# A change to a kernel

A Trainium2 kernel in Tile. Each change is traced through the code before it is run; then its result is given, and at the end why.

## The inputs

From the reference program:

~~~python
D_MODEL = 1024
BATCH = 1
SEQ = 256
DEPTH = 1
MEM_LEN = 256
DA_HEADS = 8
DA_DK = D_MODEL // (2 * DA_HEADS)
DA_DV = 2 * DA_DK
Q_BLOCK = 128
RET_HEADS = 4
RET_DV = D_MODEL // RET_HEADS
RET_DK = RET_DV // 2
RET_CHUNK = 128
MEM_HEADS = 4
MEM_DH = D_MODEL // MEM_HEADS
N_BRANCH = 3
BRANCH_W = D_MODEL
N_GROUPS = 4
EXPERTS_PER_GROUP = 4
N_EXPERTS = N_GROUPS * EXPERTS_PER_GROUP
EXPERT_TOPK = 2
D_FF_EXPERT = D_MODEL // 2
DEEPNORM_ALPHA = (2.0 * DEPTH) ** 0.25
DEEPNORM_BETA = (8.0 * DEPTH) ** -0.25
EPS = 1e-5
SPLIT_SIZES = (DA_HEADS * 2 * DA_DK, DA_HEADS * 2 * DA_DK, DA_HEADS * DA_DV,
               RET_HEADS * RET_DK, RET_HEADS * RET_DK, RET_HEADS * RET_DV, RET_HEADS * RET_DV,
               MEM_HEADS * MEM_DH, N_BRANCH * D_MODEL)
SPLIT_POINTS = tuple(int(v) for v in np.cumsum(SPLIT_SIZES)[:-1])
IN_WIDTH = int(sum(SPLIT_SIZES))
VALUE_SLOTS = (2, 5)
_first_inputs = first_inputs
_narrow_inputs = first_inputs
DEPTH_2 = 2
BLOCK = 128
def setup_inputs(seed=0):
    out = dict(first_inputs(seed))
    for name, value in second_inputs(seed + 1).items():
        if name != "x":
            out[name + "_2"] = value
    return out
def setup_inputs(seed=0):
    import zlib
    import numpy as np
    out = dict(_drawn_inputs(seed))
    spreads = {}
    factors = {}
    for name, (base, spread) in spreads.items():
        noise = np.random.default_rng([zlib.crc32(name.encode()), seed]).standard_normal(out[name].shape)
        drawn = base * np.exp(spread * noise) if base else spread * noise
        out[name] = __import__('jax').numpy.asarray(drawn.astype(out[name].dtype))
    for name, factor in factors.items():
        out[name] = (out[name] * factor).astype(out[name].dtype)
    return out
~~~

## The kernel

This version passes the check below. Parts that the changes do not touch are left out, as marked.

~~~python
import math
import numpy as np
import concourse.bass as bass
from concourse import mybir
F32 = mybir.dt.float32
F32R = mybir.dt.float32r
I32 = mybir.dt.int32
ALU = mybir.AluOpType
AF = mybir.ActivationFunctionType
AX = mybir.AxisListType.X
D = 1024
T = 256
KT = 8
# ... lines 14 to 16 left out
LAM_INIT = 0.8 - 0.6 * math.exp(-0.3 * 0)
BIG = 1e30
CAP = 128
N_RING = 8
N_HL = 4
N_B = 10
N_S = 9
COLS = {}
# ... lines 25 to 31 stand in the diff
ROWS = {n: i for i, n in enumerate(("ln1", "ln2", "n00", "n01", "n10", "n11", "sg"))}
SROW = {"b_r": (0, 20), "sink": (20, 28), "lam": (28, 284)}
def shape_tables():
    i = np.arange(128)
    ident = np.eye(128, dtype=np.float32)
    triu = (i[:, None] < i[None, :]).astype(np.float32)
    ones = np.ones((128, 128), np.float32)
    iota = np.broadcast_to(i[None, :], (128, 128)).astype(np.float32)
    dec = np.broadcast_to(8.0 - np.arange(8)[None, :], (128, 8)).astype(np.float32)
    basic = np.concatenate([ident, triu, ones, iota, dec], 1)
# ... lines 42 to 47 left out
    lg = np.log(1.0 - 2.0 ** (-5.0 - np.arange(4)))
# ... lines 49 to 52 left out
    for tt in range(2):
# ... lines 54 to 56 left out
    band = np.zeros((2, 128, 4, 256), np.float64)
# ... lines 58 to 63 left out
    band = band.transpose(1, 0, 2, 3).reshape(128, 2048).astype(np.float32)
    return {"t_basic": basic, "t_da": da, "t_ret": ret, "t_gqa": gqa, "t_band": band}
def layout(v):
    def feat(a, n):
        return np.asarray(a).reshape(n, 128).T
# ... lines 69 to 72 left out
    o["memT"] = xt(v["mem"])
    o["x"] = np.asarray(v["x"]).reshape(256, 1024)
    lg, lb = np.asarray(v["ln_g_2"]), np.asarray(v["ln_b_2"])
# ... lines 76 to 82 stand in the diff
    o["srow"] = np.concatenate([np.asarray(a).reshape(1, -1) for a in (
        v["b_rg"], v["b_re"], v["ev_sink_2"], v["da_lambda"])], 1)
    o["w_r1"] = np.concatenate([np.asarray(v["w_rg"])[0], np.asarray(v["w_re"])[0]], 1)
# ... lines 86 to 88 left out
    for n, name, shape in (
            ("w_in", "w_in", (1024, 10240)), ("w_mem_kv", "w_mem_kv", (1024, 2048)),
            ("w_branch", "w_branch", (3, 1024, 1024)), ("w_o", "w_o", (1024, 1024)),
            ("w1", "w1", (16, 1024, 512)), ("w3", "w3", (16, 1024, 512)), ("w2", "w2", (16, 512, 1024)),
            ("ada_w", "ada_w_2", (2, 1024, 6144)), ("ada_b", "ada_b_2", (2, 6144)),
            ("ev_w_in", "ev_w_in_2", (1024, 1280)), ("ev_pool_w", "ev_pool_w_2", (4, 128, 128)),
# ... lines 95 to 101 left out
def body(tc, I, out, stop=None):
    nc = tc.nc
    V, A, P, G = nc.vector, nc.scalar, nc.tensor, nc.gpsimd
    PS = bass.MemoryType.PSUM
    ring = tc.tile_pool(name="ring", bufs=N_RING)
    hlp = tc.tile_pool(name="hl", bufs=N_HL)
    con = tc.tile_pool(name="con", bufs=1)
    bp = tc.tile_pool(name="big", bufs=N_B)
    sp = tc.tile_pool(name="small", bufs=N_S)
    tp = tc.tile_pool(name="tiny", bufs=2)
    pp = tc.tile_pool(name="psum", bufs=2, space=PS)
    import contextlib
    with contextlib.ExitStack() as st:
        ring, hlp, con, bp, sp, tp, pp = [st.enter_context(p) for p in (ring, hlp, con, bp, sp, tp, pp)]
        def big(shape, dt=F32, name="b"):
            return bp.tile([128] + shape, dt, name=name, tag="B")
        def sm(shape, dt=F32, name="s"):
            return sp.tile([128] + shape, dt, name=name, tag="S")
        def tiny(shape, name, dt=F32, bufs=2):
            return tp.tile([128] + shape, dt, name=name, tag=name, bufs=bufs)
        def ps(shape, tag, dt=F32, parts=128):
            return pp.tile([parts] + shape, dt, name="ps_" + tag, tag=tag, bufs={"acc": 4, "y": 2, "m": 2}[tag])
# ... lines 124 to 127 left out
        def split(src, shape):
            h = hlp.tile([128] + shape, F32R, name="h", tag="h")
            l = hlp.tile([128] + shape, F32R, name="l", tag="l")
            A.copy(h, src)
            V.tensor_tensor(l, src, h.bitcast(F32), op=ALU.subtract)
            return h, l
        def mm3(o, ah, al, bh, bl, first, last):
            P.matmul(o, ah, bh, start=first, stop=False)
            P.matmul(o, ah, bl, start=False, stop=False)
            P.matmul(o, al, bh, start=False, stop=last)
        def dense_f_pair(raw, xh, xl, view=None):
            o = ps([2, 256], "acc")
# ... lines 140 to 152 left out
        def w_cols(w, c0, n=256):
            return w[:, c0:c0 + n].rearrange("(k p) n -> p k n", p=128)
        def dense_f(w, c0, n, xh, xl, evac):
# ... lines 156 to 194 stand in the diff
                b = ps([4, 128], "m")
                for j in range(4):
# ... lines 197 to 226 stand in the diff
        w_in = I["w_in"]
        def keep_f(dst, half=False):
            def ev(i, o):
                if i % 2:
                    A.copy(dst[:, 2 * i:2 * i + 2], o)
                else:
                    V.tensor_copy(dst[:, 2 * i:2 * i + 2], o)
            return ev
        def keep_t(dst):
            def ev(c, tt, o):
                if tt:
                    A.copy(dst[:, tt, c * 512:(c + 1) * 512], o)
                else:
                    V.tensor_copy(dst[:, tt, c * 512:(c + 1) * 512], o)
            return ev
        mk = big([8, 256], name="mk")
# ... lines 243 to 255 stand in the diff
        lp = con.tile([128, 2, 64], F32, name="lp")
        V.tensor_tensor(lp, lv[:, :, 0], lv[:, :, 1], op=ALU.mult)
        ls = con.tile([128, 2], F32, name="ls")
        V.tensor_reduce(ls, lp, op=ALU.add, axis=AX)
# ... lines 260 to 266 left out
        V.tensor_scalar(cth, cth, 0.5, 0.5, op0=ALU.mult, op1=ALU.add)
# ... lines 268 to 270 left out
        yh, yl = big([8, 256], F32R, "yh"), big([8, 256], F32R, "yl")
        sc = 256 ** -0.5
# ... lines 273 to 308 left out
        def gate_branch(n, yh, yl, first):
            for i in range(4):
                th = sm([2, 256], name="th")
                raw = ld(w_cols(w_in, 7168 + n * 1024 + i * 256), [8, 256])
                o = dense_f_pair(raw, xh, xl)
                for j in range(2):
                    f = n * 8 + 2 * i + j
                    A.activation(th[:, j], o[:, j], AF.Tanh, bias=hbg[:, f:f + 1], scale=0.5)
                raw = ld(w_cols(I["w_branch"][n], i * 256), [8, 256])
                o = dense_f_pair(raw, yh, yl)
                m = merged[:, 2 * i:2 * i + 2]
                if first:
                    V.scalar_tensor_tensor(m, th, 1.0, o, op0=ALU.add, op1=ALU.mult)
                else:
                    V.scalar_tensor_tensor(th, th, 1.0, o, op0=ALU.add, op1=ALU.mult)
                    V.tensor_tensor(m, m, th, op=ALU.add)
        gate_branch(2, yh, yl, True)
# ... lines 326 to 360 stand in the diff
            vh = slice(h * 128, (h + 1) * 128)
            P.matmul(o[:, 0], aT[:, 256:384], dv_[:, 0, vh], start=True, stop=True)
# ... lines 363 to 387 left out
        yh, yl = big([8, 256], F32R, "yh"), big([8, 256], F32R, "yl")
        for h in range(4):
# ... lines 390 to 414 left out
            for j in range(2):
                f = 2 * h + j
                A.activation(y[:, j], zt[:, j], AF.Identity, bias=col("gn_b")[:, f:f + 1], scale=col("gn_g")[:, f:f + 1])
            fs = slice(2 * h, 2 * h + 2)
            V.scalar_tensor_tensor(y, y, 0.5, rg[:, fs], op0=ALU.mult, op1=ALU.mult)
# ... lines 420 to 429 stand in the diff
                for kk in range(2):
                    raw = ld(I["ada_w"][l, kk * 512:(kk + 1) * 512, c0:c0 + 512]
                             .rearrange("(k p) n -> p k n", p=128), [4, 512])
                    for j in range(4):
# ... lines 434 to 452 stand in the diff
            A.activation(gh[:, fs], merged[:, fs], AF.Copy, scale=0.5)
            V.scalar_tensor_tensor(gl[:, fs], merged[:, fs], 0.5, gh[:, fs].bitcast(F32), op0=ALU.mult, op1=ALU.subtract)
# ... lines 455 to 469 stand in the diff
            mx = tiny([2], name + "m")
            V.tensor_reduce(mx, vals, op=ALU.max, axis=AX)
# ... lines 472 to 532 left out
        def route_top2(tT, wr):
            o = logits(tT, wr, 8)
            lg = tiny([2, 8], "lg2", bufs=1)
            V.tensor_copy(lg, o)
            o1, v1 = first_max(lg, 8, "t1")
            V.scalar_tensor_tensor(lg, o1, -BIG, lg, op0=ALU.mult, op1=ALU.add)
            o2, v2 = first_max(lg, 8, "t2")
            V.tensor_tensor(v2, v2, v1, op=ALU.subtract)
            e2 = tiny([2], "e2", bufs=1)
            A.activation(e2, v2, AF.Exp)
            den = tiny([2], "den", bufs=1)
            V.tensor_scalar(den, e2, 1.0, None, op0=ALU.add)
            V.reciprocal(den, den)
            V.tensor_tensor(e2, e2, den, op=ALU.mult)
            comb, mask = tiny([2, 8], "comb", bufs=1), tiny([2, 8], "mask", bufs=1)
            V.tensor_tensor(mask, o1, o2, op=ALU.add)
            V.tensor_tensor(o1, o1, bc(den, 8), op=ALU.mult)
# ... lines 550 to 556 stand in the diff
            P.matmul(rk[:, 1], ones, mask[:, 0], start=True, stop=False)
            P.matmul(rk[:, 1], triu, mask[:, 1], start=False, stop=True)
            P.matmul(rk[:, 2], ones, mask[:, 0], start=True, stop=False)
# ... lines 560 to 562 left out
            cnti = tiny([1], "cnti", I32, bufs=1)
            V.tensor_copy(cnti, cnt)
            pos = tiny([2, E], "pos", bufs=1)
# ... lines 566 to 573 stand in the diff
                    for w in (wg, wu):
                        for kk in range(2):
                            seq.append((w[e, kk * 512:(kk + 1) * 512, cs].rearrange("(k p) n -> p k n", p=128), [4, 512]))
                if i > 0:
                    e, c = units[i - 1]
                    for kk in range(2):
                        r0 = c * 512 + kk * 256
                        seq.append((wd[e, r0:r0 + 256, :].rearrange("(k p) n -> p k n", p=128), [2, 1024]))
            loaded = []
            def need(i):
# ... lines 584 to 627 stand in the diff
                for tt in range(2):
                    for j in range(2):
                        V.tensor_scalar(S[:, tt, j], iota, pos[:, tt, 2 * q + j:2 * q + j + 1], None, op0=ALU.is_equal)
# ... lines 631 to 656 left out
            def in_half(e, widx):
                o = ps([512], "acc")
                xg = pair[e]["xg"]
                for kk in range(2):
                    raw = need(widx + kk)
                    for g in range(2):
                        h, l = split(raw[:, 2 * g:2 * g + 2], [2, 512])
                        for j in range(2):
                            k = kk * 4 + g * 2 + j
                            mm3(o, xg[:, 0, k], xg[:, 1, k], h[:, j], l[:, j], k == 0, k == KT - 1)
                return o
            def down(i, hh, widx):
# ... lines 669 to 702 left out
                if e % 2:
                    for tt in range(2):
                        for hf in range(2):
                            hs = slice(hf * 512, (hf + 1) * 512)
                            b = ps([512], "m")
                            for n, (ee, i_) in enumerate(((e - 1, 0), (e - 1, 1), (e, 0), (e, 1))):
# ... lines 709 to 752 stand in the diff
            V.tensor_tensor(b1, col(bname), scm, op=ALU.mult)
# ... lines 754 to 792 stand in the diff
            raw = ring.tile([128, 8, 256], F32, name="w", tag="w")
            for b in range(2):
# ... lines 795 to 797 left out
        raw = ld(w_cols(ew, 1024), [8, 256])
        h, l = split(raw[:, :, 0:128], [8, 128])
        o = ps([256], "acc")
# ... lines 801 to 804 left out
        o = ps([2, 128], "acc")
        for tt in range(2):
            ts = slice(tt * 128, (tt + 1) * 128)
# ... lines 808 to 826 stand in the diff
                pr = slice(kv * 64, kv * 64 + 64)
                s = ps([2, 256], "y")
# ... lines 829 to 832 left out
                mx = tiny([2], "mx")
# ... lines 834 to 851 left out
                A.copy(pT, b)
                for n in range(2):
# ... lines 854 to 860 stand in the diff
                P.matmul(b, pt_[:, n, g * 128:(g + 1) * 128], band[:, n, g], start=n == 0, stop=n == 1)
            pl = sm([256], name="pl")
# ... lines 863 to 865 left out
            psc = col("pool_scale")[:, g:g + 1]
            A.activation(mixh[:, g], b, AF.Copy, scale=psc)
# ... lines 868 to 878 stand in the diff
            raw = ld(I["f_down"][i * 256:(i + 1) * 256, :].rearrange("(k p) n -> p k n", p=128), [2, 1024])
            for j in range(2):
                h, l = split(raw[:, j], [1024])
                for tt in range(2):
                    ts = slice(tt * 128, (tt + 1) * 128)
                    for hf in range(2):
                        hs = slice(hf * 512, (hf + 1) * 512)
                        mm3(yb[tt][hf], fh[:, j, ts], fl[:, j, ts], h[:, hs], l[:, hs],
                            i == 0 and j == 0, i == NP - 1 and j == 1)
        prev = None
        for i in range(NP):
# ... lines 890 to 893 left out
            raw = ld(w_cols(I["f_up"], i * 256), [8, 256])
# ... lines 895 to 897 left out
            A.copy(fh, sg)
            V.tensor_tensor(fl, sg, fh.bitcast(F32), op=ALU.subtract)
# ... lines 900 to 929 stand in the diff
            for tt in range(2):
                P.matmul(b[:, tt], vv[:, tt, g * 128:(g + 1) * 128], wsT[:, g], start=True, stop=True)
            s = sm([2, 128], name="sv")
            V.tensor_tensor(s, b, bsr[:, g, None, :].to_broadcast([128, 2, 128]), op=ALU.add)
            sf = s.rearrange("p a n -> p (a n)")
# ... lines 935 to 967 stand in the diff
    I = {n: nc.dram_tensor("in_%s_dram" % n, a.shape, mybir.dt.from_np(a.dtype), kind="ExternalInput").ap()
         for n, a in arrays.items()}
# ... lines 970 to 980 left out
~~~

## The check

Each version is built for the chip and then run in the instruction-level simulator with its race detector on. The run must end, and the outputs must be finite and agree with the reference within bounds. A version can fail by a data race, a semaphore race, a deadlock, NaN or inf, wrong values, a read of memory that it has not written, or a refusal by the build. The simulator fills memory that was never written with NaN and refuses most reads of bytes that still belong to an earlier tile. Tile gives a tile its slot at its first write; tiles of one tag take their slots in the order in which the code first writes them, while other ready work may be reordered; a deadlock over slots is found when the kernel is built. The race detector takes semaphore waits and drains, with what follows from them, as order. Queue order serves between TensorE's matmuls and transposes, except in the row-tile case below; on another engine it does not order a compute instruction's write after an earlier compute instruction's read, whatever the distance. It also counts as data races, when nothing orders them, two engines on one PSUM bank and 32-partition quadrant, reads included; two matmuls from different row tiles of one tiling mode into one bank and quadrant; and two Pool instructions in which different Q7 cores both read or both write the same 16 partitions, the cores being counted from each operand's start partition. A wait on an engine's compute instruction covers its earlier compute instructions. Most reads of SBUF or PSUM bytes last written under another tensor's name are refused, padding included.

## Change 1, to the kernel above

~~~diff
--- before.py
+++ after.py
@@ -25,7 +25,7 @@
 _n = 0
 for _name, _w in (("b_gate", 24), ("norm_g", 1), ("gn_g", 8), ("gn_b", 8), ("pool_scale", 4),
                   ("ln2_g", 8), ("ln2_b", 8), ("g00", 8), ("b00", 8), ("g01", 8), ("b01", 8),
-                  ("c", 8)):
+                  ("c", 8), ("ada_b", 96), ("ln1_g", 8), ("ln1_b", 8), ("g10", 8), ("b10", 8)):
     COLS[_name] = (_n, _n + _w)
     _n += _w
 N_COLS = _n
@@ -76,7 +76,8 @@
     o["cols"] = np.concatenate([
         feat(v["b_gate"], 24), feat(v["da_norm_g"], 1), feat(v["ret_gn_g"], 8), feat(v["ret_gn_b"], 8),
         feat(v["ev_pool_scale_2"], 4), feat(v["ln2_g"], 8), feat(v["ln2_b"], 8),
-        feat(lg[0, 0], 8), feat(lb[0, 0], 8), feat(lg[0, 1], 8), feat(lb[0, 1], 8), feat(v["c_2"], 8)], 1)
+        feat(lg[0, 0], 8), feat(lb[0, 0], 8), feat(lg[0, 1], 8), feat(lb[0, 1], 8), feat(v["c_2"], 8), feat(v["ada_b_2"], 96),
+        feat(v["ln1_g"], 8), feat(v["ln1_b"], 8), feat(lg[1, 0], 8), feat(lb[1, 0], 8)], 1)
     o["rows"] = np.concatenate([np.asarray(a).reshape(1, 1024) for a in (
         v["ln1_g"], v["ln1_b"], v["ln2_g"], v["ln2_b"], lg[0, 0], lb[0, 0], lg[0, 1], lb[0, 1],
         lg[1, 0], lb[1, 0], lg[1, 1], lb[1, 1], v["od_sg_ln_g_2"], v["od_sg_ln_b_2"])], 0).reshape(7, 2048)
@@ -156,39 +157,61 @@
             for i in range(n // 256):
                 raw = ld(w_cols(w, c0 + i * 256), [8, 256])
                 evac(i, dense_f_pair(raw, xh, xl))
-        def dense_t(w, c0, n, xh, xl, evac):
+        def dense_t(w, c0, n, xh, xl, evac, apart=()):
             for c in range(n // 512):
                 o = [ps([512], "acc"), ps([512], "acc")]
+                gr = []
+                def prod(tt, g):
+                    h, l = gr[g]
+                    ts = slice(tt * 128, (tt + 1) * 128)
+                    for j in range(2):
+                        k = g * 2 + j
+                        mm3(o[tt], xh[:, k, ts], xl[:, k, ts], h[:, j], l[:, j], k == 0, k == KT - 1)
                 for kk in range(2):
                     raw = ld(w[kk * 512:(kk + 1) * 512, c0 + c * 512:c0 + (c + 1) * 512]
                              .rearrange("(k p) n -> p k n", p=128), [4, 512])
                     for g in range(2):
-                        h, l = split(raw[:, 2 * g:2 * g + 2], [2, 512])
-                        for tt in range(2):
-                            for j in range(2):
-                                k = kk * 4 + g * 2 + j
-                                ts = slice(tt * 128, (tt + 1) * 128)
-                                mm3(o[tt], xh[:, k, ts], xl[:, k, ts], h[:, j], l[:, j], k == 0, k == KT - 1)
+                        gr.append(split(raw[:, 2 * g:2 * g + 2], [2, 512]))
+                        if c not in apart:
+                            prod(0, 2 * kk + g)
+                            prod(1, 2 * kk + g)
                 for tt in range(2):
+                    if c in apart:
+                        for g in range(4):
+                            prod(tt, g)
                     evac(c, tt, o[tt])
         def rsqrt(dst, src, shape):
             v = tiny(shape, "rs%d" % int(np.prod(shape)))
             V.tensor_scalar(v, src, EPS, None, op0=ALU.add)
             G.tensor_tensor(dst, v, mhalf[:, 0:1].to_broadcast([128] + shape) if len(shape) == 1
                             else mhalf[:, 0:1, None].to_broadcast([128] + shape), op=ALU.pow)
-        def ln_stats(t, tt):
-            s6 = tiny([2, 6], "ln6")
-            for i in range(2):
-                V.bn_stats(s6[:, i], t[:, tt, i * 512:(i + 1) * 512])
+        def ln_new():
+            return [tiny([2, 6], "ln6", bufs=4) for _ in range(2)]
+        def ln_part(s6, t, tt, hf):
+            V.bn_stats(s6[tt][:, hf], t[:, tt, hf * 512:(hf + 1) * 512])
+        def ln_norm(s6, t, tt):
             mv = tiny([2], "lnmv")
-            V.bn_aggr(mv, s6)
+            V.bn_aggr(mv, s6[tt])
             r = tiny([1], "lnr")
             rsqrt(r, mv[:, 1:2], [1])
-            return mv, r
+            nm = tiny([1], "lnm")
+            V.scalar_tensor_tensor(nm, mv[:, 0:1], -1.0, r, op0=ALU.mult, op1=ALU.mult)
+            V.tensor_scalar(t[:, tt, 0:512], t[:, tt, 0:512], mv[:, 0:1], r[:, 0:1], op0=ALU.subtract, op1=ALU.mult)
+            A.activation(t[:, tt, 512:1024], t[:, tt, 512:1024], AF.Identity, bias=nm, scale=r)
+        def ln_affine(t, tt, rows):
+            V.tensor_tensor(t[:, tt], t[:, tt], rows[:, 0], op=ALU.mult)
+            V.tensor_tensor(t[:, tt], t[:, tt], rows[:, 1], op=ALU.add)
+        def affine_feat(dst, b, s1, b1, k0):
+            for j in range(4):
+                k = k0 + j
+                if j % 2:
+                    A.activation(dst[:, j], b[:, j], AF.Identity, bias=b1[:, k:k + 1], scale=s1[:, k:k + 1])
+                else:
+                    V.tensor_scalar(dst[:, j], b[:, j], s1[:, k:k + 1], b1[:, k:k + 1], op0=ALU.mult, op1=ALU.add)
         def row_pair(name):
             t = big([2, 1024], name="rows")
             i = ROWS[name]
-            G.dma_start(t, I["rows"][i:i + 1].rearrange("o (a n) -> o a n", a=2).to_broadcast([128, 2, 1024]))
+            nc.sync.dma_start(t, I["rows"][i:i + 1].rearrange("o (a n) -> o a n", a=2).to_broadcast([128, 2, 1024]))
             return t
         def to_feat(src, tt, emit):
             for q in range(2):
@@ -197,30 +220,11 @@
                     k = q * 4 + j
                     P.transpose(b[:, j], src[:, tt, k * 128:(k + 1) * 128], ident)
                 emit(q * 4, b)
-        basic = con.tile([128, 520], F32, name="basic")
-        nc.sync.dma_start(basic, I["t_basic"])
-        ident, triu, ones = basic[:, 0:128], basic[:, 128:256], basic[:, 256:384]
-        iota, dec = basic[:, 384:512], basic[:, 512:520]
-        identr = con.tile([128, 128], F32R, name="identr")
-        V.tensor_copy(identr, ident)
-        cols = con.tile([128, N_COLS], F32, name="cols")
-        G.dma_start(cols, I["cols"])
-        srow = con.tile([128, 284], F32, name="srow")
-        G.dma_start(srow, I["srow"].to_broadcast([128, 284]))
-        mhalf = con.tile([128, 1], F32, name="mhalf")
-        V.memset(mhalf, -0.5)
-        def col(name):
-            a, b = COLS[name]
-            return cols[:, a:b]
-        hbg = con.tile([128, 24], F32, name="hbg")
-        V.tensor_scalar(hbg, col("b_gate"), 0.5, None, op0=ALU.mult)
-        ng = con.tile([128, 1], F32, name="ng")
-        V.tensor_scalar(ng, col("norm_g"), 1.0 - LAM_INIT, None, op0=ALU.mult)
-        def hl_of(src, sh=None, sl=None, shape=(8, 256)):
-            h = big(list(shape), F32R, "ah") if sh is None else sh
-            l = big(list(shape), F32R, "al") if sl is None else sl
-            A.copy(h, src)
-            V.tensor_tensor(l, src, h.bitcast(F32), op=ALU.subtract)
+        def hl_of(src):
+            h, l = big([8, 256], F32R, "ah"), big([8, 256], F32R, "al")
+            for k in range(0, 8, 2):
+                A.copy(h[:, k:k + 2], src[:, k:k + 2])
+                V.tensor_tensor(l[:, k:k + 2], src[:, k:k + 2], h[:, k:k + 2].bitcast(F32), op=ALU.subtract)
             return h, l
         mT = ld(I["memT"].rearrange("p (k t) -> p k t", k=8), [8, 256])
         mh, ml = hl_of(mT)
@@ -243,13 +247,36 @@
         dense_f(I["w_mem_kv"], 0, 1024, mh, ml, keep_f(mk))
         xT = ld(I["xT"].rearrange("p (k t) -> p k t", k=8), [8, 256])
         xh, xl = hl_of(xT)
+        basic = con.tile([128, 520], F32, name="basic")
+        nc.sync.dma_start(basic, I["t_basic"])
+        ident, triu, ones = basic[:, 0:128], basic[:, 128:256], basic[:, 256:384]
+        iota, dec = basic[:, 384:512], basic[:, 512:520]
+        identr = con.tile([128, 128], F32R, name="identr")
+        V.tensor_copy(identr, ident)
+        cols = con.tile([128, N_COLS], F32, name="cols")
+        nc.sync.dma_start(cols, I["cols"])
+        srow = con.tile([128, 284], F32, name="srow")
+        nc.sync.dma_start(srow, I["srow"].to_broadcast([128, 284]))
+        wr1 = con.tile([128, 8, 20], F32, name="wr1")
+        nc.sync.dma_start(wr1, I["w_r1"].rearrange("(k p) n -> p k n", p=128))
+        wr2 = con.tile([128, 8, 8], F32, name="wr2")
+        nc.sync.dma_start(wr2, I["w_r2"].rearrange("(k p) n -> p k n", p=128))
+        mhalf = con.tile([128, 1], F32, name="mhalf")
+        V.memset(mhalf, -0.5)
+        def col(name):
+            a, b = COLS[name]
+            return cols[:, a:b]
+        hbg = con.tile([128, 24], F32, name="hbg")
+        V.tensor_scalar(hbg, col("b_gate"), 0.5, None, op0=ALU.mult)
+        ng = con.tile([128, 1], F32, name="ng")
+        V.tensor_scalar(ng, col("norm_g"), 1.0 - LAM_INIT, None, op0=ALU.mult)
         mv = big([2, 1024], name="mv")
         dense_t(I["w_mem_kv"], 1024, 1024, mh, ml, keep_t(mv))
         mq = big([8, 256], name="mq")
         dense_f(w_in, 6144, 1024, xh, xl, keep_f(mq))
         tab = big([1920], name="tab")
-        G.dma_start(tab[:, 0:384], I["t_da"])
-        G.dma_start(tab[:, 384:1920], I["t_ret"])
+        nc.sync.dma_start(tab[:, 0:384], I["t_da"])
+        nc.sync.dma_start(tab[:, 384:1920], I["t_ret"])
         t_da = tab[:, 0:384]
         t_ret = tab[:, 384:1920].rearrange("p (h n) -> p h n", h=4)
         lv = srow[:, SROW["lam"][0]:SROW["lam"][1]].rearrange("p (a b n) -> p a b n", a=2, b=2)
@@ -326,35 +353,36 @@
         yh, yl = big([8, 256], F32R, "yh"), big([8, 256], F32R, "yl")
         sc = 64 ** -0.5
         for h in range(8):
-            s = sp.tile([128, 2, 384], F32, name="dS", tag="dS", bufs=1)
+            s = [sm([384], name="dS") for _ in range(2)]
             sl_ = -(2.0 ** (-(h + 1.0))) / sc
             for c in range(2):
                 pr = slice(c * 64, (c + 1) * 64)
                 sp_ = ps([384], "y")
                 P.matmul(sp_[:, 0:256], dq[pr, h, 128:256], dk[pr, h, :], start=True, stop=True)
                 P.matmul(sp_[:, 256:384], dq[pr, h, 0:128], dk[pr, h, 0:128], start=True, stop=True)
-                V.scalar_tensor_tensor(s[:, c], t_da, sl_, sp_, op0=ALU.mult, op1=ALU.add)
+                V.scalar_tensor_tensor(s[c], t_da, sl_, sp_, op0=ALU.mult, op1=ALU.add)
             mx = tiny([2, 2], "mx4")
-            V.tensor_reduce(mx[:, 0], s[:, :, 256:384], op=ALU.max, axis=AX)
-            V.tensor_reduce(mx[:, 1], s[:, :, 0:256], op=ALU.max, axis=AX)
+            for c in range(2):
+                V.tensor_reduce(mx[:, 0, c:c + 1], s[c][:, 256:384], op=ALU.max, axis=AX)
+                V.tensor_reduce(mx[:, 1, c:c + 1], s[c][:, 0:256], op=ALU.max, axis=AX)
             nb = tiny([2, 2], "nb4")
             V.tensor_scalar(nb, mx, -sc, None, op0=ALU.mult)
             su = tiny([2, 2], "su4")
             rng = (slice(256, 384), slice(0, 256))
             for tt in range(2):
                 for c in range(2):
-                    A.activation(s[:, c, rng[tt]], s[:, c, rng[tt]], AF.Exp, bias=nb[:, tt, c:c + 1], scale=sc,
+                    A.activation(s[c][:, rng[tt]], s[c][:, rng[tt]], AF.Exp, bias=nb[:, tt, c:c + 1], scale=sc,
                                  accum_out=su[:, tt, c:c + 1])
             r = tiny([2, 2], "r4")
             V.reciprocal(r, su)
             V.tensor_scalar(r[:, :, 1], r[:, :, 1], nlam[:, 0:1], None, op0=ALU.mult)
             for tt in range(2):
-                V.tensor_scalar(s[:, 1, rng[tt]], s[:, 1, rng[tt]], r[:, tt, 1:2], None, op0=ALU.mult)
-                V.scalar_tensor_tensor(s[:, 0, rng[tt]], s[:, 0, rng[tt]], r[:, tt, 0:1], s[:, 1, rng[tt]],
+                V.tensor_scalar(s[1][:, rng[tt]], s[1][:, rng[tt]], r[:, tt, 1:2], None, op0=ALU.mult)
+                V.scalar_tensor_tensor(s[0][:, rng[tt]], s[0][:, rng[tt]], r[:, tt, 0:1], s[1][:, rng[tt]],
                                        op0=ALU.mult, op1=ALU.add)
             at = ps([384], "m")
             for j in range(3):
-                P.transpose(at[:, j * 128:(j + 1) * 128], s[:, 0, j * 128:(j + 1) * 128], ident)
+                P.transpose(at[:, j * 128:(j + 1) * 128], s[0][:, j * 128:(j + 1) * 128], ident)
             aT = sm([384], name="aT")
             A.copy(aT, at)
             o = ps([2, 128], "m")
@@ -420,10 +448,12 @@
             A.copy(yh[:, fs], y)
             V.tensor_tensor(yl[:, fs], y, yh[:, fs].bitcast(F32), op=ALU.subtract)
         def ada(l, q, want):
+            one = 1.0 if q in (1, 2, 4, 5) else 0.0
             if want == "col":
                 dst = con.tile([128, 8], F32, name="ac%d%d" % (l, q))
             else:
                 dst = bp.tile([128, 1024], F32, name="ar%d%d" % (l, q), tag="B")
+                nc.sync.dma_start(dst, I["ada_b"][l:l + 1, q * 1024:(q + 1) * 1024].to_broadcast([128, 1024]))
             for c in range(2):
                 c0 = q * 1024 + c * 512
                 a = ps([512], "acc")
@@ -434,19 +464,28 @@
                         P.matmul(a[32 * j:32 * j + 32], cz[:, kk * 4 + j], raw[:, j], start=kk == 0, stop=kk == 1)
                 sb = sm([512], name="ada")
                 A.copy(sb, a)
-                G.dma_start(sb[1:2, :], I["ada_b"][l:l + 1, c0:c0 + 512])
                 b = ps([512], "acc")
                 if want == "col":
                     for j in range(4):
                         P.matmul(b[:, j:j + 1], sb[:, j * 128:(j + 1) * 128], ones[:, 0:1], start=True, stop=True)
-                    V.tensor_scalar(dst[:, c * 4:c * 4 + 4], b[:, 0:4], 1.0 if q in (1, 4) else 0.0, None, op0=ALU.add)
+                    k0 = (l * 6 + q) * 8 + c * 4
+                    V.scalar_tensor_tensor(dst[:, c * 4:c * 4 + 4], b[:, 0:4], one, col("ada_b")[:, k0:k0 + 4],
+                                           op0=ALU.add, op1=ALU.add)
                 else:
+                    cs = slice(c * 512, (c + 1) * 512)
                     P.matmul(b, ones, sb, start=True, stop=True)
-                    V.tensor_scalar(dst[:, c * 512:(c + 1) * 512], b, 0.0 if q in (0, 3) else 1.0, None, op0=ALU.add)
+                    V.scalar_tensor_tensor(dst[:, cs], b, one, dst[:, cs], op0=ALU.add, op1=ALU.add)
             return dst
-        gate_branch(1, yh, yl, False)
+        def ada_col(l, q, row):
+            b = ps([8], "acc")
+            for k in range(8):
+                P.matmul(b[:, k:k + 1], row[0:1, k * 128:(k + 1) * 128], ones[0:1, 0:1], start=True, stop=True)
+            dst = con.tile([128, 8], F32, name="acc%d%d" % (l, q))
+            V.tensor_copy(dst, b)
+            return dst
         sh_m0 = ada(0, 0, "col")
         sc_m0 = ada(0, 1, "col")
+        gate_branch(1, yh, yl, False)
         gh, gl = big([8, 256], F32R, "gh"), big([8, 256], F32R, "gl")
         for i in range(4):
             fs = slice(2 * i, 2 * i + 2)
@@ -455,15 +494,12 @@
         xr = big([2, 1024], name="xr")
         nc.sync.dma_start(xr, I["x"].rearrange("(a p) n -> p a n", p=128))
         rows = row_pair("ln1")
+        s6 = ln_new()
         def ev_o(c, tt, o):
             x_ = xr[:, tt, c * 512:(c + 1) * 512]
             V.scalar_tensor_tensor(x_, x_, ALPHA1, o, op0=ALU.mult, op1=ALU.add)
-        dense_t(I["w_o"], 0, 1024, gh, gl, ev_o)
-        def ln_full(t, tt, rows):
-            mv, r = ln_stats(t, tt)
-            V.tensor_scalar(t[:, tt], t[:, tt], mv[:, 0:1], r[:, 0:1], op0=ALU.subtract, op1=ALU.mult)
-            V.tensor_tensor(t[:, tt], t[:, tt], rows[:, 0], op=ALU.mult)
-            V.tensor_tensor(t[:, tt], t[:, tt], rows[:, 1], op=ALU.add)
+            ln_part(s6, xr, tt, c)
+        dense_t(I["w_o"], 0, 1024, gh, gl, ev_o, apart=(1,))
         def done(t):
             nc.sync.dma_start(out.rearrange("o (a p) n -> p (o a) n", p=128), t)
         def first_max(vals, n, name):
@@ -550,7 +586,7 @@
             V.tensor_tensor(o2, o2, bc(e2, 8), op=ALU.mult)
             V.tensor_tensor(comb, o1, o2, op=ALU.add)
             return comb, mask
-        def moe(name, th_, tl_, tT, comb, mask, acc, E, F, wg, wu, wd, out_row):
+        def moe(th_, tl_, tT, comb, mask, acc, E, F, wg, wu, wd, out_row, s6):
             NCH = F // 512
             rk = ps([3, E], "y")
             P.matmul(rk[:, 0], triu, mask[:, 0], start=True, stop=True)
@@ -566,8 +602,9 @@
             V.scalar_tensor_tensor(pos, rk[:, 0:2], 1.0, mask, op0=ALU.add, op1=ALU.mult)
             V.tensor_scalar(pos, pos, -1.0, None, op0=ALU.add)
             units = [(e, c) for e in range(E) for c in range(NCH)]
-            seq = []
+            seq, first = [], []
             for i in range(len(units) + 1):
+                first.append(len(seq))
                 if i < len(units):
                     e, c = units[i]
                     cs = slice(c * 512, (c + 1) * 512)
@@ -584,44 +621,6 @@
                 while len(loaded) <= i:
                     loaded.append(ld(*seq[len(loaded)]))
                 return loaded[i]
-            need(N_RING - 1)
-            n_max = nc.values_load(cnti[0:1, 0:1], min_val=0, max_val=T)
-            with tc.If(n_max > CAP):
-                cov = tiny([2, E], "cov", bufs=1)
-                V.scalar_tensor_tensor(cov, pos, CAP - 0.5, comb, op0=ALU.is_gt, op1=ALU.mult)
-                with tc.For_i(0, E, 1) as e:
-                    for f in range(F // 128):
-                        fs = slice(f * 128, (f + 1) * 128)
-                        w1 = hlp.tile([128, 8, 128], F32, name="fw1", tag="h")
-                        nc.sync.dma_start(w1, wg[bass.ds(e, 1), :, fs].rearrange("o (k p) n -> p (o k) n", p=128))
-                        w3 = hlp.tile([128, 8, 128], F32, name="fw3", tag="l")
-                        nc.sync.dma_start(w3, wu[bass.ds(e, 1), :, fs].rearrange("o (k p) n -> p (o k) n", p=128))
-                        w2 = hlp.tile([128, 1024], F32, name="fw2", tag="h")
-                        nc.sync.dma_start(w2, wd[bass.ds(e, 1), fs, :].rearrange("o p n -> p (o n)"))
-                        g, u = ps([256], "acc"), ps([256], "acc")
-                        for k in range(KT):
-                            P.matmul(g, w1[:, k], tT[:, k], start=k == 0, stop=k == KT - 1)
-                        for k in range(KT):
-                            P.matmul(u, w3[:, k], tT[:, k], start=k == 0, stop=k == KT - 1)
-                        hT = sm([256], name="fhT")
-                        A.activation(hT, g, AF.Silu)
-                        V.tensor_tensor(hT, hT, u, op=ALU.mult)
-                        for tt in range(2):
-                            for hf in range(2):
-                                y = ps([512], "y")
-                                hs = slice(hf * 512, (hf + 1) * 512)
-                                P.matmul(y, hT[:, tt * 128:(tt + 1) * 128], w2[:, hs], start=True, stop=True)
-                                if out_row is None:
-                                    V.scalar_tensor_tensor(acc[:, tt, hs], y, cov[:, tt, 0:1], acc[:, tt, hs],
-                                                           op0=ALU.mult, op1=ALU.add)
-                                else:
-                                    yy = sm([512], name="fyy")
-                                    V.scalar_tensor_tensor(yy, y, cov[:, tt, 0:1], out_row[:, hs],
-                                                           op0=ALU.mult, op1=ALU.mult)
-                                    V.tensor_tensor(acc[:, tt, hs], acc[:, tt, hs], yy, op=ALU.add)
-                    nxt = tiny([2, E], "nxt", bufs=1)
-                    V.tensor_copy(nxt[:, :, 0:E - 1], cov[:, :, 1:E])
-                    V.tensor_copy(cov[:, :, 0:E - 1], nxt[:, :, 0:E - 1])
             pair = {}
             def gather(q):
                 S = sm([2, 2, 128], F32R, "S")
@@ -709,44 +708,88 @@
                                 P.matmul(b, pair[ee]["ST"][:, tt * 128:(tt + 1) * 128], pair[ee]["ys"][:, i_, hs],
                                          start=n == 0, stop=n == 3)
                             V.tensor_tensor(acc[:, tt, hs], acc[:, tt, hs], b, op=ALU.add)
-            gather(0)
-            prev = None
-            w = 0
-            for i, (e, c) in enumerate(units):
+                            if e == E - 1:
+                                ln_part(s6, acc, tt, hf)
+            def halves(i):
+                e, w = units[i][0], first[i]
                 g = in_half(e, w)
-                w += 2
                 sg = sm([512], name="sg")
                 A.activation(sg, g, AF.Silu)
-                u = in_half(e, w)
-                w += 2
+                u = in_half(e, w + 2)
                 hh = sm([512], name="hh")
                 V.tensor_tensor(hh, sg, u, op=ALU.mult)
-                if prev is not None:
-                    down(i - 1, prev, w)
-                    w += 2
+                return hh
+            gather(0)
+            need(3)
+            prev = halves(0)
+            need(3 + N_RING)
+            n_max = nc.values_load(cnti[0:1, 0:1], min_val=0, max_val=T)
+            with tc.If(n_max > CAP):
+                cov = tiny([2, E], "cov", bufs=1)
+                V.scalar_tensor_tensor(cov, pos, CAP - 0.5, comb, op0=ALU.is_gt, op1=ALU.mult)
+                with tc.For_i(0, E, 1) as e:
+                    for f in range(F // 128):
+                        fs = slice(f * 128, (f + 1) * 128)
+                        w1 = hlp.tile([128, 8, 128], F32, name="fw1", tag="h")
+                        nc.sync.dma_start(w1, wg[bass.ds(e, 1), :, fs].rearrange("o (k p) n -> p (o k) n", p=128))
+                        w3 = hlp.tile([128, 8, 128], F32, name="fw3", tag="l")
+                        nc.sync.dma_start(w3, wu[bass.ds(e, 1), :, fs].rearrange("o (k p) n -> p (o k) n", p=128))
+                        w2 = hlp.tile([128, 1024], F32, name="fw2", tag="h")
+                        nc.sync.dma_start(w2, wd[bass.ds(e, 1), fs, :].rearrange("o p n -> p (o n)"))
+                        g, u = ps([256], "acc"), ps([256], "acc")
+                        for k in range(KT):
+                            P.matmul(g, w1[:, k], tT[:, k], start=k == 0, stop=k == KT - 1)
+                        for k in range(KT):
+                            P.matmul(u, w3[:, k], tT[:, k], start=k == 0, stop=k == KT - 1)
+                        hT = sm([256], name="fhT")
+                        A.activation(hT, g, AF.Silu)
+                        V.tensor_tensor(hT, hT, u, op=ALU.mult)
+                        for tt in range(2):
+                            for hf in range(2):
+                                y = ps([512], "y")
+                                hs = slice(hf * 512, (hf + 1) * 512)
+                                P.matmul(y, hT[:, tt * 128:(tt + 1) * 128], w2[:, hs], start=True, stop=True)
+                                if out_row is None:
+                                    V.scalar_tensor_tensor(acc[:, tt, hs], y, cov[:, tt, 0:1], acc[:, tt, hs],
+                                                           op0=ALU.mult, op1=ALU.add)
+                                else:
+                                    yy = sm([512], name="fyy")
+                                    V.scalar_tensor_tensor(yy, y, cov[:, tt, 0:1], out_row[:, hs],
+                                                           op0=ALU.mult, op1=ALU.mult)
+                                    V.tensor_tensor(acc[:, tt, hs], acc[:, tt, hs], yy, op=ALU.add)
+                    nxt = tiny([2, E], "nxt", bufs=1)
+                    V.tensor_copy(nxt[:, :, 0:E - 1], cov[:, :, 1:E])
+                    V.tensor_copy(cov[:, :, 0:E - 1], nxt[:, :, 0:E - 1])
+            if NCH == 1:
+                gather(1)
+            for i in range(1, len(units)):
+                e, c = units[i]
+                hh = halves(i)
+                down(i - 1, prev, first[i] + 4)
                 if c == NCH - 1 and e % 2 == 0 and e + 2 < E:
                     gather(e // 2 + 1)
                 prev = hh
-            down(len(units) - 1, prev, w)
+            down(len(units) - 1, prev, first[len(units)])
         x1T = big([8, 256], name="x1T")
         x1h, x1l = big([2, 1024], F32R, "x1h"), big([2, 1024], F32R, "x1l")
-        wr1 = con.tile([128, 8, 20], F32, name="wr1")
-        G.dma_start(wr1, I["w_r1"].rearrange("(k p) n -> p k n", p=128))
         for tt in range(2):
-            ln_full(xr, tt, rows)
+            ln_norm(s6, xr, tt)
             def ev(k0, b, tt=tt):
-                A.copy(x1T[:, k0:k0 + 4, tt * 128:(tt + 1) * 128], b)
+                affine_feat(x1T[:, k0:k0 + 4, tt * 128:(tt + 1) * 128], b, col("ln1_g"), col("ln1_b"), k0)
             to_feat(xr, tt, ev)
+        comb, mask = route_hier(x1T, wr1)
+        for tt in range(2):
+            ln_affine(xr, tt, rows)
             A.copy(x1h[:, tt], xr[:, tt])
             V.tensor_tensor(x1l[:, tt], xr[:, tt], x1h[:, tt].bitcast(F32), op=ALU.subtract)
             A.activation(xr[:, tt], xr[:, tt], AF.Copy, scale=ALPHA1)
         if stop == "x1":
             return done(xr)
-        comb, mask = route_hier(x1T, wr1)
-        moe("e1", x1h, x1l, x1T, comb, mask, xr, 16, 512, I["w1"], I["w3"], I["w2"], None)
+        s6 = ln_new()
+        moe(x1h, x1l, x1T, comb, mask, xr, 16, 512, I["w1"], I["w3"], I["w2"], None, s6)
         if stop == "m1":
             return done(xr)
-        def norm_mod(t, rname, sname, bname, scm, shm):
+        def norm_mod(s6, t, rname, sname, bname, scm, shm):
             rows = row_pair(rname)
             s1, b1 = tiny([8], "s1"), tiny([8], "b1")
             V.tensor_tensor(s1, col(sname), scm, op=ALU.mult)
@@ -754,39 +797,36 @@
             V.tensor_tensor(b1, b1, shm, op=ALU.add)
             hh, hl = big([8, 256], F32R, "hh"), big([8, 256], F32R, "hl")
             for tt in range(2):
-                mv, r = ln_stats(t, tt)
-                V.tensor_scalar(t[:, tt], t[:, tt], mv[:, 0:1], r[:, 0:1], op0=ALU.subtract, op1=ALU.mult)
+                ln_norm(s6, t, tt)
                 def ev(k0, b, tt=tt):
                     v = sm([4, 128], name="hv")
                     ts = slice(tt * 128, (tt + 1) * 128)
-                    for j in range(4):
-                        k = k0 + j
-                        if j % 2:
-                            A.activation(v[:, j], b[:, j], AF.Identity, bias=b1[:, k:k + 1], scale=s1[:, k:k + 1])
-                        else:
-                            V.tensor_scalar(v[:, j], b[:, j], s1[:, k:k + 1], b1[:, k:k + 1], op0=ALU.mult, op1=ALU.add)
+                    affine_feat(v, b, s1, b1, k0)
                     A.copy(hh[:, k0:k0 + 4, ts], v)
                     V.tensor_tensor(hl[:, k0:k0 + 4, ts], v, hh[:, k0:k0 + 4, ts].bitcast(F32), op=ALU.subtract)
                 to_feat(t, tt, ev)
-            for tt in range(2):
-                V.tensor_tensor(t[:, tt], t[:, tt], rows[:, 0], op=ALU.mult)
-                V.tensor_tensor(t[:, tt], t[:, tt], rows[:, 1], op=ALU.add)
-            return hh, hl
-        def residual(t, row):
+            def finish():
+                for tt in range(2):
+                    ln_affine(t, tt, rows)
+            return hh, hl, finish
+        def residual(t, row, s6):
             def ev(c, tt, o):
                 cs = slice(c * 512, (c + 1) * 512)
                 y = sm([512], name="rr")
                 V.tensor_tensor(y, o, row[:, cs], op=ALU.mult)
                 V.scalar_tensor_tensor(t[:, tt, cs], t[:, tt, cs], ALPHA2, y, op0=ALU.mult, op1=ALU.add)
+                ln_part(s6, t, tt, c)
             return ev
         xx = xr
-        hh, hl = norm_mod(xx, "ln2", "ln2_g", "ln2_b", sc_m0, sh_m0)
+        hh, hl, fin = norm_mod(s6, xx, "ln2", "ln2_g", "ln2_b", sc_m0, sh_m0)
         if stop == "x2":
+            fin()
             return done(xx)
         ew = I["ev_w_in"]
         pq = big([2048], name="pq")
         pt_ = pq[:, 0:1024].rearrange("p (a n) -> p a n", a=2)
         qT = pq[:, 1024:2048].rearrange("p (a n) -> p a n", a=4)
+        dense_t(ew, 0, 512, hh, hl, keep_t(pt_), apart=(0,))
         kT = sm([256], name="kT")
         vt = sm([2, 128], name="vt")
         for i in range(2):
@@ -808,19 +848,20 @@
             for k in range(KT):
                 mm3(o[:, tt], hh[:, k, ts], hl[:, k, ts], h[:, k], l[:, k], k == 0, k == KT - 1)
         V.tensor_copy(vt, o)
+        fin()
         t_gqa = sm([2, 256], name="gqa")
-        G.dma_start(t_gqa, I["t_gqa"].rearrange("p (a n) -> p a n", a=2))
+        nc.sync.dma_start(t_gqa, I["t_gqa"].rearrange("p (a n) -> p a n", a=2))
         band = big([2, 4, 256], name="band")
-        G.dma_start(band, I["t_band"].rearrange("p (a g n) -> p a g n", a=2, g=4))
+        nc.sync.dma_start(band, I["t_band"].rearrange("p (a g n) -> p a g n", a=2, g=4))
         wpool = sm([4, 128], name="wpool")
-        G.dma_start(wpool, I["ev_pool_w"].rearrange("g c d -> c g d"))
+        nc.sync.dma_start(wpool, I["ev_pool_w"].rearrange("g c d -> c g d"))
         mixh, mixl = big([8, 256], F32R, "mixh"), big([8, 256], F32R, "mixl")
         sc = 64 ** -0.5
         sink = srow[:, SROW["sink"][0]:SROW["sink"][1]]
         sinks = con.tile([128, 8], F32, name="sinks")
         V.tensor_scalar(sinks, sink, 1.0 / sc, None, op0=ALU.mult)
         for h2 in range(4):
-            ob = ps([256], "y")
+            ob = ps([256], "m")
             for hb in range(2):
                 h = 2 * h2 + hb
                 kv, j = h // 4, h % 4
@@ -854,7 +895,6 @@
                     P.matmul(ob[hb * 64:hb * 64 + 64], vt[:, n, kv * 64:kv * 64 + 64], pT[:, n], start=n == 0, stop=n == 1)
             A.copy(mixh[:, 4 + h2], ob)
             V.tensor_tensor(mixl[:, 4 + h2], ob, mixh[:, 4 + h2].bitcast(F32), op=ALU.subtract)
-        dense_t(ew, 0, 512, hh, hl, keep_t(pt_))
         for g in range(4):
             b = ps([256], "m")
             for n in range(2):
@@ -868,11 +908,14 @@
             V.scalar_tensor_tensor(mixl[:, g], b, psc, mixh[:, g].bitcast(F32), op0=ALU.mult, op1=ALU.subtract)
         gm0 = ada(0, 2, "row")
         sh_f0, sc_f0 = ada(0, 3, "col"), ada(0, 4, "col")
-        dense_t(I["ev_w_out"], 0, 1024, mixh, mixl, residual(xx, gm0))
-        hh, hl = norm_mod(xx, "n00", "g00", "b00", sc_f0, sh_f0)
+        gf0 = ada(0, 5, "row")
+        s6 = ln_new()
+        dense_t(I["ev_w_out"], 0, 1024, mixh, mixl, residual(xx, gm0, s6), apart=(1,))
+        hh, hl, fin = norm_mod(s6, xx, "n00", "g00", "b00", sc_f0, sh_f0)
         if stop == "x3":
+            fin()
             return done(xx)
-        gf0 = ada(0, 5, "row")
+        sh_m1, sc_m1 = ada(1, 0, "col"), ada(1, 1, "col")
         NP = 11
         yb = [[ps([512], "y"), ps([512], "y")], [ps([512], "m"), ps([512], "m")]]
         def ffn_down(i, fh, fl):
@@ -900,30 +943,38 @@
             if prev is not None:
                 ffn_down(i - 1, *prev)
             prev = (fh, fl)
-        sh_m1, sc_m1 = ada(1, 0, "col"), ada(1, 1, "col")
+            if i == 0:
+                fin()
         ffn_down(NP - 1, *prev)
-        ev = residual(xx, gf0)
+        s6 = ln_new()
+        ev = residual(xx, gf0, s6)
         for tt in range(2):
             for hf in range(2):
                 ev(hf, tt, yb[tt][hf])
-        hh, hl = norm_mod(xx, "n01", "g01", "b01", sc_m1, sh_m1)
+        hh, hl, fin = norm_mod(s6, xx, "n01", "g01", "b01", sc_m1, sh_m1)
         if stop == "x4":
+            fin()
             return done(xx)
+        gm1 = ada(1, 2, "row")
         uT, vv = big([8, 256], name="uT"), big([2, 1024], name="vv")
+        s6 = ln_new()
         def ev_v(c, tt, o):
             A.activation(vv[:, tt, c * 512:(c + 1) * 512], o, AF.Gelu_apprx_tanh)
+            ln_part(s6, vv, tt, c)
         def ev_u(i, o):
             A.activation(uT[:, 2 * i:2 * i + 2], o, AF.Gelu_apprx_tanh)
-        dense_t(I["od_w_in"], 1024, 1024, hh, hl, ev_v)
+        dense_t(I["od_w_in"], 1024, 1024, hh, hl, ev_v, apart=(0,))
         rows = row_pair("sg")
         for tt in range(2):
-            ln_full(vv, tt, rows)
-        dense_f(I["od_w_in"], 0, 1024, hh, hl, ev_u)
+            ln_norm(s6, vv, tt)
+            ln_affine(vv, tt, rows)
         wsb = big([2048], name="wsb")
         wsT = wsb[:, 0:1024].rearrange("p (g n) -> p g n", g=8)
         bsr = wsb[:, 1024:2048].rearrange("p (g n) -> p g n", g=8)
-        G.dma_start(wsb[:, 0:1024], I["w_sT"])
-        G.dma_start(wsb[:, 1024:2048], I["b_s"].to_broadcast([128, 1024]))
+        nc.sync.dma_start(wsb[:, 0:1024], I["w_sT"])
+        nc.sync.dma_start(wsb[:, 1024:2048], I["b_s"].to_broadcast([128, 1024]))
+        dense_f(I["od_w_in"], 0, 1024, hh, hl, ev_u)
+        fin()
         uh, ul = big([8, 256], F32R, "uh"), big([8, 256], F32R, "ul")
         for g in range(8):
             b = ps([2, 128], "m")
@@ -935,33 +986,40 @@
             V.tensor_tensor(sf, sf, uT[:, g], op=ALU.mult)
             A.copy(uh[:, g], sf)
             V.tensor_tensor(ul[:, g], sf, uh[:, g].bitcast(F32), op=ALU.subtract)
-        gm1 = ada(1, 2, "row")
         shr, scr = ada(1, 3, "row"), ada(1, 4, "row")
-        dense_t(I["od_w_out"], 0, 1024, uh, ul, residual(xx, gm1))
+        shc, scc = ada_col(1, 3, shr), ada_col(1, 4, scr)
+        s6 = ln_new()
+        dense_t(I["od_w_out"], 0, 1024, uh, ul, residual(xx, gm1, s6), apart=(1,))
         gf1 = ada(1, 5, "row")
         rows = row_pair("n10")
         hT = big([8, 256], name="hT")
         ht = big([2, 1024], name="ht")
         th_, tl_ = big([2, 1024], F32R, "th"), big([2, 1024], F32R, "tl")
-        wr2 = con.tile([128, 8, 8], F32, name="wr2")
-        G.dma_start(wr2, I["w_r2"].rearrange("(k p) n -> p k n", p=128))
+        s1, b1 = tiny([8], "s1"), tiny([8], "b1")
+        V.tensor_tensor(s1, col("g10"), scc, op=ALU.mult)
+        V.tensor_tensor(b1, col("b10"), scc, op=ALU.mult)
+        V.tensor_tensor(b1, b1, shc, op=ALU.add)
         for tt in range(2):
-            ln_full(xx, tt, rows)
+            ln_norm(s6, xx, tt)
+            def ev(k0, b, tt=tt):
+                affine_feat(hT[:, k0:k0 + 4, tt * 128:(tt + 1) * 128], b, s1, b1, k0)
+            to_feat(xx, tt, ev)
+        comb, mask = route_top2(hT, wr2)
+        for tt in range(2):
+            ln_affine(xx, tt, rows)
             V.tensor_tensor(ht[:, tt], xx[:, tt], scr, op=ALU.mult)
             V.tensor_tensor(ht[:, tt], ht[:, tt], shr, op=ALU.add)
-            def ev(k0, b, tt=tt):
-                A.copy(hT[:, k0:k0 + 4, tt * 128:(tt + 1) * 128], b)
-            to_feat(ht, tt, ev)
             A.copy(th_[:, tt], ht[:, tt])
             V.tensor_tensor(tl_[:, tt], ht[:, tt], th_[:, tt].bitcast(F32), op=ALU.subtract)
             A.activation(xx[:, tt], xx[:, tt], AF.Copy, scale=ALPHA2)
         if stop == "x5":
             return done(xx)
-        comb, mask = route_top2(hT, wr2)
-        moe("e2", th_, tl_, hT, comb, mask, xx, 8, 3584, I["m_gate"], I["m_up"], I["m_down"], gf1)
         rows = row_pair("n11")
+        s6 = ln_new()
+        moe(th_, tl_, hT, comb, mask, xx, 8, 3584, I["m_gate"], I["m_up"], I["m_down"], gf1, s6)
         for tt in range(2):
-            ln_full(xx, tt, rows)
+            ln_norm(s6, xx, tt)
+            ln_affine(xx, tt, rows)
             nc.sync.dma_start(out[0, tt * 128:(tt + 1) * 128, :], xx[:, tt])
 def build(nc, arrays, stop=None):
     import concourse.tile as tile
~~~

### Trace

1. The hunks, in order.
- `COLS`, `layout`: `cols` grows from 101 to 229 columns.
- `dense_t`: `apart` keeps four splits (tags h, l).
- `ln_*`, `affine_feat`: statistics in tag ln6 (bufs 4); two engines read PSUM tile `b`.
- `row_pair`, tables: DMAs move from `G` to `nc.sync`.
- `hl_of` is sliced; constants move below `xT`.
- DA loop: `dS` becomes two S tiles.
- `ada`, `ada_col`: bias path, tag acc, tag B.
- `moe`: `first`, `halves`, the `If` moved behind unit 0, ring tag w.
- ln1, `norm_mod`: affine deferred, in `norm_mod` to `fin`; `residual` takes `s6`.
- GQA: `ob` from y to m; the `pt_` projection earlier.
- FFN, odd layer, tail: `ada`, `fin`, `row_pair("n11")` moved.

2. Columns. The old widths sum to 24+1+8+8+4+7×8 = 101. The new names follow `layout` in the same order. `feat(ada_b_2, 96)` puts element l×6144+q×1024+k×128+p in column (l×6+q)×8+k. For l=1, q=1, c=1, `k0` = 60, columns 60 to 63, features 512 to 1023 of that slot. The indices agree.

3. `apart`. Can four splits be live? With `c in apart`, `gr` collects g = 0..3 before any `prod`: four h and four l, against `N_HL = 4`. The previous chunk's splits are released by matmuls already written, so the slots come free. `prod(0, 0..3)` runs k = 0..7 with start at 0 and stop at 7, and `o[0]`, `o[1]` are separate tiles, hence separate banks. Otherwise `2 * kk + g` gives 0, 1, 2, 3, the old k. An exact fit.

4. Statistics. Is each `s6[tt][:, hf]` written before `bn_aggr`? For `w_o`, `ev_w_out`, `od_w_in`, `od_w_out`, c = 0, 1 and tt = 0, 1 cover all four. The FFN loop covers four. In `moe` they are taken at `e == E - 1` (15, 7; both odd, so inside `if e % 2`), after the last add to `acc`; the fallback adds come earlier. Each pair is read before the pair after next is written, so four slots suffice. `ln_norm`: (t−mean)×r on VectorE, t×r+nm with nm = −mean×r on ScalarE; equal values, disjoint columns, fp32 `[128,1]` operands.

5. `affine_feat`. ScalarE and VectorE alternately read `b`, one bank of 4×128 fp32. The Trainium skill, "PSUM — Partial Sum Buffer", counts two engines reading one bank and quadrant as a collision. All four reads are of one tile, and Tile serialises same-bank pairs of two engines within a tensor; that closes it.

6. Moved constants. Does anything read `ident`, `cols`, `mhalf` before the new place? Before it stand `hl_of`, `dense_f` and `keep_f`, whose printed lines use none. `lv`, `hbg` and the routers come later. Lines 124 to 127 and 140 to 152 are left out. On `nc.sync`: the Trainium skill, "DMA: Bandwidth & Descriptors", reserves cast and accumulate for GpSimd and lets a source repeat. Destinations are F32, the printed tables are float32, nothing accumulates. The 20-element `wr1` rows give 8 descriptors a partition, far under the limit.

7. DA scores. `s[c]` is 384×4 = 1536 B, within the 2048 B of `sm([512])`. It is written whole before the reductions; `mx[:, 0, c]` and `mx[:, 1, c]` keep the old tt layout. Both tiles are released within the head, with `aT` a third of nine slots. Space: 3072 B of `dS` leave; 512 B of `cols` and a few tiny tiles arrive.

8. `ada`. Removing the DMA leaves `sb[1]` as copied from `a`, whose four quadrants `32*j` are all written, so nothing unwritten is summed. The old code overwrote that partition, so it held no part of the product. `one` matches the old constants for every call: col q = 0, 1, 3, 4 give 0, 1, 0, 1; row q = 2, 3, 4, 5 give 1, 0, 1, 1. For rows, the DMA writes `dst` before `(b + one) + dst`. `ada_col`: `row[0:1, ...]` and `ones[0:1, 0:1]` both start at partition 0, so all eight matmuls share one row tile; each has start and stop on its own column, and a start clears bits, not data. `b` is fully written before the copy. Names `acc13`, `acc14` differ from `ac..`.

9. `moe` indices. `seq`: unit 0 is 0–3, `first[1]` = 4 (4–7, down 8–9), `first[2]` = 10. `down(i-1, .., first[i]+4)` gives 8 for i=1, 14 for i=2; the last uses `first[len(units)]`, where only down weights stand. `need(3 + N_RING)` loads through 11: entries 0–3 are released by `halves(0)`, written before the `If`, and 4–11 fill eight slots. The `If` body uses h, l, acc, y, S but not w; `halves(0)` leaves only `prev` and gather tiles live. Gathers: for NCH=1, i=0 is outside the loop, and `gather(1)` covers it; i=2 gathers 2, i=12 gathers 7, i=14 none. For NCH=7, i=6 gathers 1 before expert 2 at i=14. Every pair arrives in time.

10. `fin`. Is the affine applied once, before the next residual? After `vt`, at `i == 0` of the FFN, after `dense_f(od_w_in)`; each precedes its `residual`, and `rows` is local to `norm_mod`. `hT` = norm×(g×scc)+(b×scc+shc) equals the old (norm×g+b)×scr+shr up to rounding. In-place `ln_affine` after the transposes is a tracked write after read.

11. `ob` in m, two slots. Lines 834 to 851, which allocate `b`, are left out. Should `b` be m, first writes run b, ob, b; the first `b` is freed by `A.copy(pT, b)`, so one slot turns while `ob` holds the other. During the FFN `yb` holds y and m entirely, and the moved `ada` calls use acc only.

12. Tag B, ten slots. Odd layer: xx, rows n01, hh, hl, gm1, vv, rows sg, wsb, uT = 9. Tail: xx, shr, scr, gf1, rows, hT, ht, th_, tl_ = 9, rows n11 the tenth. shr, scr, rows, ht go after tt=1, before `gather(0)` needs anything. In the expert loop `hT` is dead after the `If`, leaving xx, gf1, th_, tl_, rows = 5 and five free. The gather and down allocations are left out.

13. Weighing. No printed line gives a fault. The tight places are exact or near fits: four splits in `N_HL`, eight ring slots across the `If`, ten B slots in the tail. The riskiest new access is `need(3 + N_RING)`, closed by `prev = halves(0)` standing before it. The forecast is a pass, with a slot deadlock in unprinted lines the remaining risk.

Verdict before the run: it passes the check (chance of passing: 77 in 100).

### Result

The version deadlocked.

~~~text
DeadlockException: Deadlock detected!
Tile fhT_12268 (needed by I-12229, BassTileConditionalBlock from kernel.py::727) is waiting for a slot of tag 'S' of pool 'small' (bufs=9); only 1 of that tag's slots is held (by ST_12038), but this control-flow block can't start until as many are free as its body uses.
Tile w_13744 (needed by I-13745, InstDMACopy from kernel.py::127) is waiting for a slot of tag 'w' (without tag= or offset=, a tile's tag is its name) of pool 'ring' (bufs=8); all of that tag's slots are held by w_12199, w_12201, w_12203, w_12205, w_12207, w_12209, w_12211, w_12213.
If the tiles on a line above must be live at the same time, raise bufs= for their tag or give some of them another tag.
  line 1036, in kernel: build(nc, arrays)
  line 1029, in build: with tile.TileContext(nc) as tc:
~~~

## Trying a fix

The message says the conditional block's `fhT` waits on tag S: ST_12038 holds one of nine slots, and the block starts only when as many are free as its body uses. The body writes `fhT` and, with `out_row`, `fyy` through `sm`. In the second `moe`, F = 3584 gives 28 `fhT` and 112 `fyy`, so likely all nine are demanded. Change 1 moved `gather(0)` before the `If`; `pair[ee]["ST"]` is read only in `down` at odd `e`, behind the `If`. That is a cycle. The eight w tiles (`need` entries 4 to 11) await readers behind the `If`, so the ninth waits too. More S slots would likely raise the demand as well. The fallback tiles can leave S; tag l is already demanded by `fw3`, is released by `halves(0)`, and costs no space.

~~~diff
--- before.py
+++ after.py
@@ -742,5 +742,5 @@
                         for k in range(KT):
                             P.matmul(u, w3[:, k], tT[:, k], start=k == 0, stop=k == KT - 1)
-                        hT = sm([256], name="fhT")
+                        hT = hlp.tile([128, 256], F32, name="fhT", tag="l")
                         A.activation(hT, g, AF.Silu)
                         V.tensor_tensor(hT, hT, u, op=ALU.mult)
@@ -754,5 +754,5 @@
                                                            op0=ALU.mult, op1=ALU.add)
                                 else:
-                                    yy = sm([512], name="fyy")
+                                    yy = hlp.tile([128, 512], F32, name="fyy", tag="l")
                                     V.scalar_tensor_tensor(yy, y, cov[:, tt, 0:1], out_row[:, hs],
                                                            op0=ALU.mult, op1=ALU.mult)
~~~

The block then asks for no S slot, so `ST` may live across it. Tag l has four slots of 4096 B; `fhT` needs 1024 B and `fyy` 2048 B, and one `fw3`, one `fhT` and two `fyy` fit together, each freed by work already written. SBUF use does not grow. The remaining risk is another tag of the block, h, l, acc or y, held by a tile of left-out gather lines, or a later fault that this deadlock hid. Chance of passing: 80 in 100.

The patched version passed the check.

The run confirms that freeing tag S from the block cures the fault for the check; the patched version was not run on a chip. It keeps the moved `gather(0)` and `halves(0)` and gives up only room for the fallback's tiles to run ahead: `fw3`, `fhT` and `fyy` now share the four slots of tag l. The try's "read only in `down`" rests partly on left-out lines; the printed reader is in `down`. Whether more S slots would raise the demand was not run.

## Why change 1 failed

The deciding rule comes from the message: for a tag of which the body uses only tiles allocated inside it, a control-flow block starts only when as many slots are free as its body uses, so a tile read behind the block must not hold a slot that this count needs. The count cannot exceed the tag's `bufs`: the version before the change allocated 140 S tiles in the second call's body with `N_S = 9` and built. The call is the second `moe`, whose 140 S tiles ask for all nine slots while `ST` holds one; at F = 512 the body has four S tiles, which fit in the eight slots that `ST` leaves.

Before the change the block stood in front of `gather(0)`, so no gather tile or `prev` crossed it.

On a chip. The build stops while the instructions are being ordered, so no program exists and nothing reaches a chip.

The trace in hindsight. Step 9 reached the place and passed over it: "The `If` body uses h, l, acc, y, S but not w; `halves(0)` leaves only `prev` and gather tiles live." Its count for w holds, but it listed S among the body's tags and did not count S slots. The overlap was visible in print: `prev` is `hh = sm([512], name="hh")`, handed to `down` after the block, while the body's `sm` calls far exceed `N_S = 9`. In the run `prev` held no slot when the build stopped; a gather tile did. The allocation of `ST` is left out, but a reader of it after the block is printed.

Step 13 is false where it says "No printed line gives a fault" and where it places the deadlock risk "in unprinted lines": the moved block and its `sm` calls are printed.

To carry over. When work is moved in front of a `tc.If` or `tc.For_i` block, list for every tag allocated inside the body the tiles that now live across the block, and compare the free slots with what the unrolled body allocates at the largest call, counted up to the tag's `bufs`. A tile may live across the block where enough slots stay free.
